# A change to a kernel

A Trainium2 kernel in raw Bass. Each change is traced through the code before it is run; then its result is given, and at the end why.

## The inputs

From the reference program:

~~~python
D_MODEL = 1024
BATCH = 1
SEQ = 512
DEPTH = 2
GRID_W = 64
CTX_LEN = 256
HEAD_DIM = 64
GQA_Q_HEADS = 8
GQA_KV_HEADS = 2
GQA_GROUP = GQA_Q_HEADS // GQA_KV_HEADS
DIFF_HEADS = 4
DIFF_V_DIM = 2 * HEAD_DIM
CONV_CH = 512
CONV_WIDTH = 31
D_FF = -(-8 * D_MODEL // (3 * 256)) * 256
Q_BLOCK = 128
ROPE_THETA = 10000.0
EPS = 1e-6
ATTN_SCALE = HEAD_DIM ** -0.5
GQA_Q_W = GQA_Q_HEADS * HEAD_DIM
GQA_KV_W = GQA_KV_HEADS * HEAD_DIM
DIFF_QK_W = DIFF_HEADS * 2 * HEAD_DIM
DIFF_V_W = DIFF_HEADS * DIFF_V_DIM
CONV_IN_W = 2 * CONV_CH
IN_WIDTHS = (GQA_Q_W, GQA_KV_W, GQA_KV_W, DIFF_QK_W, DIFF_QK_W, DIFF_V_W, CONV_IN_W)
D_IN = sum(IN_WIDTHS)
IN_OFFSETS = tuple(int(v) for v in np.cumsum(IN_WIDTHS)[:-1])
N_BRANCH = 3
kernel_name = "hybrid_gqa_diffattn_conformer_prefix_dit"
~~~

The reference program's inputs, by name, type and shape:

~~~text
x: float32 [1, 512, 1024]
c: float32 [1, 1024]
ctx: float32 [1, 256, 1024]
c_ctx: float32 [1024]
w_mod: float32 [2, 1024, 6144]
b_mod: float32 [2, 6144]
g_norm1: float32 [2, 1024]
w_in: float32 [2, 1024, 3328]
w_gate: float32 [2, 1024, 3072]
b_gate: float32 [2, 3072]
g_q_gqa: float32 [2, 64]
g_k_gqa: float32 [2, 64]
g_q_diff: float32 [2, 64]
g_k_diff: float32 [2, 64]
lambda_q1: float32 [2, 64]
lambda_k1: float32 [2, 64]
lambda_q2: float32 [2, 64]
lambda_k2: float32 [2, 64]
g_subln: float32 [2, 128]
w_dw: float32 [2, 31, 512]
b_dw: float32 [2, 512]
g_conv_ln: float32 [2, 512]
b_conv_ln: float32 [2, 512]
w_a: float32 [2, 512, 1024]
w_b: float32 [2, 512, 1024]
w_c: float32 [2, 512, 1024]
w_out: float32 [2, 1024, 1024]
g_norm2: float32 [2, 1024]
w_ffn_in: float32 [2, 1024, 5632]
w_ffn_out: float32 [2, 2816, 1024]
~~~

## The kernel

This version passes the check below. Parts that the changes do not touch are left out, as marked.

~~~python
from contextlib import ExitStack, contextmanager
import math
import numpy as np
import concourse.bass as bass
from concourse import mybir
F32 = mybir.dt.float32
F32R = mybir.dt.float32r
ALU = mybir.AluOpType
ACT = mybir.ActivationFunctionType
AX_X = mybir.AxisListType.X
P = 128
D = 1024
KC = D // P
DEPTH = 2
LAT, CTX = 512, 256
TOK = LAT + CTX
# ... lines 17 to 20 left out
CONV_CH, TAPS = 512, 31
CC = CONV_CH // P
PAD = TAPS // 2
TAPS4 = 8
UW = PAD + LAT + PAD + CTX + PAD + 1
D_FF = 2816
FC = D_FF // P
HEADS = 8
FILL = {
# ... lines 30 to 37 left out
GROUPS = [(0, 8), (8, 8), (16, 6)]
SLOTS, STAGES = 3, 2
EARLY = 4
AHEAD = [(1, 2, 3), (1, 2, 3, 4)]
LIGHT = [(0, 2), (0, 0), (0, 2), (5, 0)]
# ... lines 43 to 53 stand in the diff
V_BGATE = V_G + DEPTH * 2 * KC * 2
V_GQK = V_BGATE + DEPTH * 24
V_GSUB = V_GQK + DEPTH * 4
V_BDW = V_GSUB + DEPTH
V_GLN = V_BDW + DEPTH * CC
V_BLN = V_GLN + DEPTH * CC
V_LAM = V_BLN + DEPTH * CC
VECS = V_LAM + DEPTH * 4 * HEAD
# ... lines 62 to 66 left out
    def at(self, name, off=0):
        v = self.n.get(name, 0) + off
        for i, per in self.loops:
            if per.get(name):
                v = i * per[name] + v
        return v
# ... lines 73 to 84 left out
def merge_order(l):
    half = lambda q, here=True: [("mod", q, None)] if l == 0 and here else []
    mod = half(0) + half(1)
    order = [("gate", 0, j) for j in range(EARLY)]
    for b in range(2):
        for j in range(KC):
            here = b == 0 and j >= EARLY
            order += half(0, here) + ([("gate", b, j)] if b or j >= EARLY else [])
            order += half(1, here) + [("branch", b, j)]
    if l == 0:
        order += mod + [("gate", 2, 1)] + mod + [("gate", 2, 2)] + mod + [("gate", 2, 3)] + mod
    else:
        order += [("gate", 2, j) for j in AHEAD[l]]
    order += [("gate", 2, 0)]
    for j in range(KC):
# ... lines 100 to 107 stand in the diff
        w += [KC * P] * 26
# ... lines 109 to 117 stand in the diff
        return [(a, LAT - a, 0), (LAT, a + n - LAT, 1)]
    return [(a, n, 0 if a < LAT else 1)]
def build(nc, xT, vecs, consts, wdw, w_mod, w_in, w_gate, w_br, w_out, w_fi, w_fo, out):
    x_next = nc.dram_tensor("x_next", (P, KC, LAT), F32).ap()
    with ExitStack() as ctx:
        def sb(name, shape, dt):
            return ctx.enter_context(nc.sbuf_tensor(name, shape, dt))
        sems = {}
        def S(name):
            if name not in sems:
                sems[name] = ctx.enter_context(nc.semaphore("s_" + name))
            return sems[name]
# ... lines 130 to 133 left out
        WHI = sb("WHI", [P, SLOTS, KC * P], F32R)
        WLO = sb("WLO", [P, SLOTS, KC * P], F32R)
        STG = sb("STG", [P, STAGES, KC * P], F32)
        X = sb("X", [P, KC, TOK], F32)
        M = sb("M", [P, KC * TOK], F32)
        U = sb("U", [P, CC * UW], F32)
        G = sb("G", [P, TOK], F32)
        T = sb("T", [P, TOK], F32)
        R = sb("R", [P, TOK], F32)
        V = sb("V", [P, V_LAM], F32)
        K = sb("K", [P, CONSTS], F32)
        WDW = sb("WDW", [P, DEPTH, CC, 4 * TAPS4], F32)
        MOD = sb("MOD", [P, DEPTH, 6, KC, 2], F32)
        A = sb("A", [P, DEPTH, 2, KC, 2], F32)
        SCX = sb("SCX", [P, 4 * KC + P - 4], F32R)
# ... lines 149 to 154 stand in the diff
        RLN = sb("RLN", [P, 2], F32)
        v4 = lambda t, o, a, b: t[:, o:o + a * b].rearrange("p (a b) -> p a b", b=b)
        cat = lambda t, k, n=TOK: v4(t, k * n, 1, n)[:, 0, :]
        QB = RB[:, 0:4 * TOK].rearrange("p (b s t) -> p b s t", b=2, s=2)
        KB = RB[:, 4 * TOK:8 * TOK].rearrange("p (b s t) -> p b s t", b=2, s=2)
        VB = RB[:, 8 * TOK:12 * TOK].rearrange("p (b s k d) -> p b s k d", b=2, s=2, k=6)
        PT = RB[:, 12 * TOK:16 * TOK].rearrange("p (s k q) -> p s k q", s=2, k=6)
        PTS = [[PT[:, s] for s in range(2)],
               [v4(RB, o * TOK, 6, 256) for o in (6, 10)]]
# ... lines 164 to 166 left out
        MOD1 = MOD[:, :, :, :, :].rearrange("p l a k s -> p (l a k s)")
        MM = M[:, 0:KC * TOK].rearrange("p (k t) -> p k t", k=KC)
        PR = M[:, 0:4 * TOK].rearrange("p (n t) -> p n t", n=4)
        XG = M[:, 4 * TOK:6 * TOK].rearrange("p (n t) -> p n t", n=2)
        XS = M[:, 6 * TOK:8 * TOK].rearrange("p (n t) -> p n t", n=2)
        OSQ, ORS = T[:, 512:768], T[:, 0:512].rearrange("p (n q) -> p n q", n=2)
        MROW = [R[0:4, 64 + MOD_GROUP * i:64 + MOD_GROUP * (i + 1)] for i in range(2)]
        FROW = [G[0:2, 16 + 256 * i:16 + 256 * (i + 1)] for i in range(2)]
# ... lines 175 to 181 stand in the diff
        ps = lambda n, w: ctx.enter_context(nc.psum_tensor(n, [P, w], F32))
        acc = [ps("acc0", 512), ps("acc1", 512)]
        aux = [ps("aux0", 512), ps("aux1", 512)]
        sco = [ps("sco0", 1024), ps("sco1", 1024)]
# ... lines 186 to 207 left out
        def next_tiles(l, j):
            wide, slim = ranges(l, True), ranges(l, False)
# ... lines 210 to 213 left out
        def slot_ends(l, j):
            fill, done, out, total = FILL[l, kind_of(j)], 0, [], 0
            ends = [(name, r, r == len(rngs) - 1) for name, rngs in next_tiles(l, j) for r in range(len(rngs))]
            for n in fill:
                total += n
                out.append(ends[done:total // KC])
                done = total // KC
            assert done == len(ends) and total == KC * done
            return out
        def last_slots(l, j):
            return {name: s for s, ends in enumerate(slot_ends(l, j)) for name, _, last in ends if last}
        def glu_count(l, j):
            pieces = [len(stream_pieces(0, n_tok(k))) for k in range(DEPTH)]
# ... lines 227 to 234 stand in the diff
            return dict(tile=2, acc=2 * nr(l))
        def madds(l, b, j):
            return 1 + sum(2 * KC * nr(k) for k in range(l)) + ((b - 1) * KC + j + 1) * nr(l)
        def ahead_store(l, j, a, w):
            if l:
                return X[:, AHEAD[l].index(j), a:a + w]
            o = CC * XW + AHEAD[l].index(j) * n_tok(l) + a
# ... lines 242 to 246 left out
        def wait_read(eng, c, kind, *backs):
            for back in backs:
                b, n = c.pair(kind, -back)
                eng.wait_ge(S(f"{kind}_free{b}"), n + 2)
# ... lines 251 to 273 left out
        at = {}
# ... lines 275 to 278 left out
        def _(sp):
            c = Counts(banks)
            def tile(src, n):
                t = c.at("tile")
                s = t % STAGES
                for h, (a, w) in enumerate(halves(n)):
                    if t >= STAGES:
                        sp.wait_ge(S("w_split"), 2 * (t - STAGES) + h + 1)
                        if h == 0 and tile_width[t - STAGES] < tile_width[t]:
# ... lines 288 to 293 stand in the diff
            sp.dma_start(V[:, :], vecs[:, 0:V_LAM]).then_inc(S("vecs"), 16)
            sp.dma_start(LAMS, vecs[:, V_LAM:VECS]).then_inc(S("lams"), 16)
            sp.dma_start(K[:, K_ONES:CONSTS], consts[:, K_ONES:CONSTS]).then_inc(S("consts"), 16)
            first_groups(0)
            sp.dma_start(X[:, :, :], xT).then_inc(S("x"), 16)
            for i in range(1, MOD_FIRST // 2):
                first_groups(i)
            mods = 2 * MOD_FIRST
            for l in range(DEPTH):
                for t in [0, 2, 1, 3, *range(4, 10)]:
                    tile(w_in[l, t], KC * P)
                    if l and t == 3:
                        sp.wait_ge(S("x_done"), l)
                        sp.dma_start(x_next, X[:, :, 0:LAT]).then_inc(S("saved"), 16)
                    if l == 0 and t == 2:
                        sp.dma_start(K[:, 0:K_ONES], consts[:, 0:K_ONES]).then_inc(S("angles"), 16)
                        sp.dma_start(WDW[:, :, :, 0:TAPS], wdw).then_inc(S("wdw"), 16)
# ... lines 311 to 313 left out
                for kind, b, j in merge_order(l):
# ... lines 315 to 321 left out
                    if kind == "branch" and (b, j) == (2, KC - 1):
                        sp.wait_ge(S("madd"), madds(l, 2, AHEAD[l][-1]))
                        sp.wait_ge(S("c_split"), CC * (l + 1))
                        if l:
                            sp.wait_ge(S("saved"), 16)
                for j in c.repeat(sp, 4, per_out(l)):
# ... lines 328 to 330 left out
                    if l == 0:
                        sp.dma_start(X[:, ks, :], xT[:, ks, :]).then_inc(S(f"x_back{j}"), 16)
                    else:
                        sp.dma_start(X[:, ks, 0:LAT], x_next[:, ks, :]).then_inc(S(f"x_back{j}"), 16)
# ... lines 335 to 349 stand in the diff
            sp.wait_ge(S("stored"), 16 * KC)
        @block.gpsimd
        def _(pool):
            c = Counts(banks)
            def split(n):
                t = c.at("tile")
                s, g = t % SLOTS, t % STAGES
                for h, (a, w) in enumerate(halves(n)):
                    pool.wait_ge(S("w_hi"), 2 * t + h + 1)
                    nc.gpsimd.tensor_tensor(WLO[:, s, a:a + w], STG[:, g, a:a + w], WHI[:, s, a:a + w].bitcast(F32),
                                            ALU.subtract).then_inc(S("w_split"), 1)
                c.step("tile")
            nc.gpsimd.memset(EC[:, 0:1], EPS).then_inc(S("ec"), 1)
            nc.gpsimd.memset(EC[:, 1:2], HEAD * EPS).then_inc(S("ec"), 1)
# ... lines 364 to 375 stand in the diff
                    for s in range(2):
# ... lines 377 to 390 stand in the diff
            c = Counts(banks)
            mod_halves = Counts(banks)
# ... lines 393 to 401 left out
            def close_acc(mm, b):
                mm.then_inc(S("acc_full"), 1)
# ... lines 404 to 412 left out
            def close_aux(mm):
                mm.then_inc(S("aux_full"), 1)
# ... lines 415 to 417 left out
            def wait_free(kind, *uses):
                for u in uses:
                    b, n = banks[kind][u]
                    pe.wait_ge(S(f"{kind}_free{b}"), n + 2)
# ... lines 422 to 427 left out
            def tile(kn, moving, rngs, ready=None, between=None, name=None, where=None, gate=False):
                s = c.at("tile") % SLOTS
                where = where or (len(rngs) - 1, kn // 2)
                for n, (a, w) in enumerate(rngs):
                    dst = open_aux() if gate else open_acc()
                    for k in range(kn):
                        if n == 0 and k in (0, kn // 2):
                            wait_half(k // (kn // 2))
                        if ready and n == 0:
                            pe.wait_ge(S(ready[0]), ready[1] + k + 1)
                        if between and (n, k) == where:
                            between()
                        mm = product(dst[:, 0:w], WHI[:, s, k * P:(k + 1) * P], WLO[:, s, k * P:(k + 1) * P],
                                     moving(0, k)[:, a:a + w], moving(1, k)[:, a:a + w], k == 0, k == kn - 1)
                    at[name, n] = c.at("aux" if gate else "acc")
                    if gate:
                        close_aux(mm)
                    else:
                        close_acc(mm, acc.index(dst))
                tile_end.append(("aux_full", c.at("aux")) if gate else ("acc_full", c.at("acc") + 1))
                c.step("tile")
            def tile_pair(rngs, others, ready, name, other, sem="h_ready", lag=0):
# ... lines 450 to 452 left out
                for step in range(KC + lag):
                    for n, k in enumerate((step, step - lag)):
# ... lines 455 to 461 left out
                        for i, (dst, (a, w)) in enumerate(zip(odsts, others) if n else zip(dsts, rngs)):
                            mm = product(dst[:, 0:w], WHI[:, s, k * P:(k + 1) * P], WLO[:, s, k * P:(k + 1) * P],
# ... lines 464 to 473 left out
            def normed(s, k):
                return H[:, s, k, :]
            def mid(s, k):
# ... lines 477 to 479 left out
            def branch_tile(l, b, j, between=None):
                tile(CC, lambda s, k: PAIR[:, HOME[4 * (b % 2) + k], s, :], ranges(l, False), name=(l, b, j, "br"),
                     ready=("bsplit", 8 * l + 4 * b) if b < 2 else ("c_split", CC * l), between=between)
            def mod_groups(l, k):
                for _ in range(k if l == 0 else 0):
                    mod_half(0)
                    mod_half(1)
            def turn_pending():
                while c.at("turn") < c.at("mod"):
                    turn_mod()
# ... lines 490 to 496 left out
            def tile_chunks(name, rngs):
                s = c.at("tile") % SLOTS
                for n, (a, w) in enumerate(rngs):
                    dst = open_acc()
                    for k in range(KC):
                        if n == 0 and k in (0, KC // 2):
                            wait_half(k // (KC // 2))
                        mm = product(dst[:, 0:w], WHI[:, s, k * P:(k + 1) * P], WLO[:, s, k * P:(k + 1) * P],
# ... lines 505 to 512 left out
            def mod_half(q):
                g = c.at("mod")
                if q == 0 and g >= 2:
                    pe.wait_ge(S("mod_row"), g)
                s = c.at("tile") % SLOTS
                row = 512 * (g % 2)
                for k in range(4):
                    if k % 2 == 0:
                        wait_half(k // 2)
                    for w in (WHI, WLO):
                        mm = nc.tensor.matmul(sco[0][:, row:row + MOD_GROUP], SCX[:, 4 * (4 * q + k):4 * (4 * q + k) + P],
                                              w[:, s, k * MOD_GROUP:(k + 1) * MOD_GROUP],
                                              start=(q == k == 0 and w is WHI), stop=(q == 1 and k == 3 and w is WLO))
                mm.then_inc(S("mod_full"), 1)
                mod_halves.step("mod")
                tile_end.append(("mod_full", mod_halves.at("mod") + 1))
                c.step("tile")
                c.step("mod", q)
            def turn_mod():
                g = c.at("turn")
                c.step("turn")
                pe.wait_ge(S("mod_row"), g + 2)
                pe.wait_ge(S("mod_sum"), g + 1)
                pe.sem_inc(S("pe_turn"), 1)
# ... lines 537 to 542 stand in the diff
                    at[name, i] = c.at("aux")
                    close_aux(nc.tensor.matmul(open_aux()[:, 0:w], BLOCK, XS[:, p, a:a + w], start=True, stop=True))
            def turn_v(name, uses):
# ... lines 546 to 552 left out
            def scores(l, g, j, q, k0):
# ... lines 554 to 557 left out
                for a, w, o in ([(0, LAT, 0), (LAT, CTX, LAT)] if k0 == 0 else [(LAT, CTX, 0)]):
                    for n, (x, y) in enumerate(((0, 0), (0, 1), (1, 0))):
                        for m in range(2):
                            h = slice(m * HEAD, m * HEAD + HEAD)
                            mm = nc.tensor.matmul(sco[m][:, o:o + w], QB[h, j % 2, x, q:q + P], KB[h, kv, y, a:a + w],
                                                  start=n == 0, stop=n == 2)
                            if n == 2 and (k0 or a):
                                mm.then_inc(S(f"scored{m}"), 1)
# ... lines 566 to 576 left out
            def weigh(name, j, g, k0, turned):
                kv = kv_buffer(j)
                wait_free("aux", *turned)
                dst = open_acc()
                for k in range(k0, 6):
                    mm = product(dst[:, 0:256], VB[:, kv, 0, k, :], VB[:, kv, 1, k, :],
# ... lines 583 to 589 left out
            def attention(l):
# ... lines 591 to 596 left out
                def slot(j, s):
                    for _ in range(FILL[l, kind_of(j + 1)][s]):
# ... lines 599 to 603 left out
                    if s == ends["q"] + 1:
                        head_sums(0, n, (l, j + 1, "qs"), uses("q"))
                    if j + 1 >= 4 and s == ends["k"] + 1:
# ... lines 607 to 612 stand in the diff
                        chunks = project(j + 1)
                    after = items[g + 1] if g + 1 < len(items) else None
                    if after:
# ... lines 616 to 657 left out
            def first_rows(n):
# ... lines 659 to 661 left out
                for k in range(KC):
                    mm = nc.tensor.matmul(sco[0][0:2, 512 * (n % 2):512 * (n % 2) + MOD_GROUP], SC[:, k, :],
                                          FIRST[:, 2 * n + k // 4, k % 4 * MOD_GROUP:(k % 4 + 1) * MOD_GROUP],
                                          start=k == 0, stop=k == KC - 1)
                mm.then_inc(S("f_full"), 1)
# ... lines 667 to 681 left out
                for m in {1: (0, 1), 3: (2, 3), 6: (4, 5), 7: (6, 7)}.get(n, ()):
                    first_turn(m)
# ... lines 684 to 690 stand in the diff
                if paired(l, 0):
                    tile_pair(wide, slim, 2 * KC * l, (l, 0, "k"), (l, 0, "q"))
                    tile(KC, normed, wide, name=(l, 0, "v"), where=(0, KC // 2),
                         between=lambda: head_sums(1, TOK, (l, 0, "ks"), uses("k", wide)))
                    head_sums(0, n, (l, 0, "qs"), uses("q", slim), "aux")
                else:
                    tile(KC, normed, wide, ready=("h_ready", 2 * KC * l), name=(l, 0, "k"))
                    tile(KC, normed, slim, name=(l, 0, "q"), between=lambda: head_sums(1, TOK, (l, 0, "ks"), uses("k", wide)))
                    tile(KC, normed, wide, name=(l, 0, "v"), between=lambda: head_sums(0, n, (l, 0, "qs"), uses("q", slim)))
                tile(KC, normed, slim, name=(l, 0, "a"), between=lambda: turn_v((l, 0, "vt"), uses("v", wide)))
# ... lines 701 to 738 left out
                turn_pending()
                at["merged", l] = dict(c.n)
                tile_pair(slim, slim, KC * l, (l, "out", 0), (l, "out", 1), "msplit", 3)
                for _ in range(2, KC):
                    tile(KC, normed, slim)
                norm(l, 1, n)
                for g, (k0, m) in enumerate(GROUPS):
# ... lines 746 to 766 stand in the diff
            split = Counts(banks)
            def wait_acc():
# ... lines 769 to 779 left out
            def hi():
                t = split.at("tile")
                if t == len(tile_width):
                    return
                s, g, n = t % SLOTS, t % STAGES, tile_width[t]
                if t >= SLOTS:
                    name, value = tile_end[t - SLOTS]
                    act.wait_ge(S(name), value)
                for h, (a, w) in enumerate(halves(n)):
                    act.wait_ge(S(f"w_load{g}_{h}"), t // STAGES * 16 + 16)
                    nc.scalar.activation(WHI[:, s, a:a + w], STG[:, g, a:a + w], ACT.Copy).then_inc(S("w_hi"), 1)
                split.step("tile")
            def fn(dst, src, f, sem=None, **kw):
# ... lines 793 to 804 left out
            def evac_norm(l, p, use, a, w, g, kind="acc"):
                b = take(use) if kind == "acc" else take_aux(use)
                src = (acc if kind == "acc" else aux)[b][:, 0:w]
                gain = V_GQK + 4 * l + g
                fn(XG[:, p, a:a + w], src, ACT.Identity, scale=V[:, gain:gain + 1], bias=EC[:, 2:3], sem="xgw")
                fn(XS[:, p, a:a + w], src, ACT.Square, sem=f"{kind}_free{b}")
            def norm_factor(name, n, is_q):
# ... lines 812 to 814 left out
                for i, (a, w) in enumerate(halves(n)):
                    u = at[name, i]
                    b = take_aux(u)
                    fn(R[:, a:a + w], aux[b][:, 0:w], ACT.Ln, scale=1.0 if is_q else 1.0 / HEAD,
                       bias=EC[:, 1:2] if is_q else EC[:, 0:1], sem=f"aux_free{b}")
# ... lines 820 to 874 left out
            def conv_bias(l, ch):
                if l == 0:
                    act.wait_ge(S("bsplit"), min(ch + 2, 4) + (ch == 3))
                fn(XC(l, ch), like(l, COS) if l else U[:, 0:conv_width(l)], ACT.Identity, scale=EC[:, 2:3],
                   bias=V[:, V_BDW + CC * l + ch:V_BDW + CC * l + ch + 1], sem="cbias")
            def attention(l):
                items = attention_items(l)
                n = n_tok(l)
                def slot(j, s):
# ... lines 884 to 896 left out
                    gain = 0 if j < 4 else 2
# ... lines 898 to 969 left out
            def mod_row():
                g = c.at("mod")
                if g >= 2:
                    act.wait_ge(S("mod_turned"), g)
                act.wait_ge(S("mod_full"), c.at("modt", 2) + 1)
                fn(MROW[g % 2], sco[0][0:4, 512 * (g % 2):512 * (g % 2) + MOD_GROUP], ACT.Copy, sem="mod_row")
                c.step("mod")
                c.step("modt", 2)
# ... lines 978 to 980 left out
            def square_out(l, j, n):
                for i in range(nr(l)):
                    kind = "aux" if j else "acc"
# ... lines 984 to 1077 left out
            act.sem_inc(S("mod_row"), 1)
# ... lines 1079 to 1101 left out
            for l in range(DEPTH):
                wide, slim = ranges(l, True), ranges(l, False)
# ... lines 1104 to 1128 left out
                for b in range(2):
                    for j in range(KC):
                        mods = l == 0 and b == 0 and j >= EARLY
# ... lines 1132 to 1149 left out
                slim = ranges(l, False)
# ... lines 1151 to 1215 left out
                for j in range(KC):
                    hi()
# ... lines 1218 to 1221 left out
                    if j != 1:
                        c.step("acc", nr(l))
# ... lines 1224 to 1245 stand in the diff
                                act.wait_ge(S(f"aux_free{bb}"), m_ + 2)
                            else:
# ... lines 1248 to 1251 left out
                    squares = l < DEPTH - 1 and g == len(GROUPS) - 1
                    if squares:
# ... lines 1254 to 1263 stand in the diff
        @block.vector
        def _(dve):
            c = Counts(banks)
# ... lines 1267 to 1275 left out
            def tt(dst, a, b, op):
                return nc.vector.tensor_tensor(dst, a, b, op)
            def rope(p, uses, kind="acc"):
                for u in uses:
                    b, n = banks[kind][u]
                    dve.wait_ge(S(f"{kind}_free{b}"), n + 2)
# ... lines 1282 to 1284 left out
                tt(G[:, 0:LAT], G[:, 0:LAT], SIN, ALU.mult).then_inc(S("rope"), 1)
                tt(XG[:, p, 0:LAT], XG[:, p, 0:LAT], COS, ALU.mult).then_inc(S("rope"), 1)
                c.step("rope", 2)
                dve.wait_ge(S("rope"), c.at("rope"))
                tt(XG[:, p, 0:LAT], XG[:, p, 0:LAT], G[:, 0:LAT], ALU.add).then_inc(S("rope2"), 1)
                c.step("rope2")
            def normed(p, n):
# ... lines 1292 to 1294 left out
                tt(XG[:, p, 0:n], XG[:, p, 0:n], R[:, 0:n], ALU.mult).then_inc(S("y"), 1)
                c.step("y")
            def normed_lo(dst, p, n):
                c.step("qhi")
                dve.wait_ge(S("qhi"), c.at("qhi"))
                tt(dst[:, 1, 0:n], XG[:, p, 0:n], dst[:, 0, 0:n].bitcast(F32), ALU.subtract).then_inc(S("qk"), 1)
            def values_lo(name, kv):
                for i in range(2):
                    b, _ = banks["aux"][at[name, i]]
# ... lines 1304 to 1313 left out
            def turned_lo(name, dst, col, k0):
                for i in range(2 if k0 == 0 else 1):
                    b, _ = banks["aux"][at[name, i]]
# ... lines 1317 to 1359 left out
            def tap_order(l):
                head = sum(sum(t) for tiles in HEAD_TAPS[l].values() for t in tiles) if l else 0
                order = [divmod(i, TAPS) for i in range(head)]
# ... lines 1363 to 1441 left out
            def mod_group(g):
# ... lines 1443 to 1445 left out
                src = v4(sco[1], 0, 2, 4)
                bias = V[:, bass.ds(g * 4 + V_BMOD, 4)].rearrange("p (k s) -> p k s", s=2)
# ... lines 1448 to 1453 stand in the diff
                tt(MOD1[:, g * 4:g * 4 + 4], sco[1][:, 512 * (n % 2):512 * (n % 2) + 4], V[:, V_BMOD + g * 4:V_BMOD + g * 4 + 4],
                   ALU.add).then_inc(S("f_sum"), 1)
            def first_gain(i):
                ks = slice(2 * i, 2 * i + 2)
                dve.wait_ge(S("f_sum"), 2 * i + 2)
                nc.vector.scalar_tensor_tensor(A[:, 0, 0, ks, :], MOD[:, 0, SC1, ks, :], 1.0, v4(V, V_G, KC, 2)[:, ks, :],
                                               ALU.add, ALU.mult).then_inc(S("f_gain"), 1)
            def gained(l, k, j, n):
                for a, w, s in norm_parts(n):
# ... lines 1463 to 1465 left out
                    nc.vector.scalar_tensor_tensor(MM[:, j, a:a + w], X[:, j, a:a + w], A[:, l, k, j, s:s + 1], R[:, a:a + w],
                                                   ALU.mult, ALU.mult).then_inc(S("ngm"), 1)
            def gained_lo(l, k, j, n):
                pieces = norm_parts(n)
                for i, (a, w, s) in enumerate(pieces):
                    c.step("ngh")
                    dve.wait_ge(S("ngh"), c.at("ngh"))
                    sh = MOD[:, l, SH1 if k == 0 else SH2, j, s:s + 1]
                    nc.vector.scalar_tensor_tensor(H[:, 1, j, a:a + w], MM[:, j, a:a + w], sh, H[:, 0, j, a:a + w].bitcast(F32),
                                                   ALU.add, ALU.subtract).then_inc(S("h_ready" if i == len(pieces) - 1 else "h_part"), 1)
# ... lines 1476 to 1481 stand in the diff
                    c.step("mod_gain")
                    dve.wait_ge(S("mod_gain"), c.at("mod_gain"))
# ... lines 1484 to 1488 left out
                def lo(j):
                    c.step("nhi")
                    dve.wait_ge(S("nhi"), c.at("nhi"))
                    tt(H[:, 1, j, 0:n], MM[:, j, 0:n], H[:, 0, j, 0:n].bitcast(F32), ALU.subtract).then_inc(S("h_ready"), 1)
# ... lines 1493 to 1505 left out
                for j in range(1, KC):
                    tt(MM[:, j, 0:n], X[:, j, 0:n], R[:, 0:n], ALU.mult).then_inc(S("ntm"), 1)
# ... lines 1508 to 1518 left out
            def residual(l, j, rngs, part, paired=False):
                for i, (a, w) in enumerate(rngs):
# ... lines 1521 to 1526 left out
                    kind, src = ("aux", aux[b]) if paired else ("acc", acc[b])
                    ps_ = stream_pieces(a, w)
                    for k, (s, m, st) in enumerate(ps_):
                        nc.vector.scalar_tensor_tensor(
                            X[:, j, s:s + m], src[:, s - a:s - a + m], MOD[:, l, part, j, st:st + 1],
                            X[:, j, s:s + m], ALU.mult, ALU.add).then_inc(S(f"{kind}_free{b}" if k == len(ps_) - 1 else "xpart"), 1)
# ... lines 1533 to 1542 left out
            tt(SCX4[:, :, 2:4], SC[:, :, :], SCX4[:, :, 0:2].bitcast(F32), ALU.subtract).then_inc(S("scx"), 1)
            for l in range(DEPTH):
                for m in range(2):
                    o = (l * 4 + m * 2) * HEAD
                    tt(G[:, 512 + (2 * l + m) * HEAD:512 + (2 * l + m + 1) * HEAD], LAMS[:, o:o + HEAD], LAMS[:, o + HEAD:o + 2 * HEAD], ALU.mult).then_inc(S("lam_mul"), 1)
            dve.wait_ge(S("lam_mul"), 4)
            for i in range(4):
                nc.vector.tensor_reduce(LM[:, i:i + 1], G[:, 512 + i * HEAD:512 + (i + 1) * HEAD], AX_X, ALU.add).then_inc(S("lam"), 1)
            dve.wait_ge(S("lam_exp"), 1)
            for l in range(DEPTH):
                init = 0.8 - 0.6 * math.exp(-0.3 * l)
                tt(LM[:, 12 + l:13 + l], LM[:, 9 + 2 * l:10 + 2 * l], LM[:, 8 + 2 * l:9 + 2 * l], ALU.subtract).then_inc(S("lam_sub"), 1)
                dve.wait_ge(S("lam_sub"), l + 1)
# ... lines 1556 to 1561 stand in the diff
                dve.wait_ge(S("nsq"), c.at("nsq"))
                own("nadd", tt(T[:, :], T[:, :], MM[:, i, :], ALU.add))
            for i in range(2):
                first_sum(2 * i)
                first_sum(2 * i + 1)
                first_gain(i)
            for l in range(DEPTH):
# ... lines 1569 to 1574 stand in the diff
                    dve.wait_ge(S("wdw_zero"), 1)
                rope(1, [at[(l, 0, "k"), r] for r in range(len(wide))])
                normed(1, TOK)
                normed_lo(KB[:, 0, :, :], 1, TOK)
                rope(0, [at[(l, 0, "q"), r] for r in range(len(slim))], "aux" if paired(l, 0) else "acc")
                normed(0, n)
# ... lines 1581 to 1583 left out
                def merge(b, j):
                    for r, (a, w) in enumerate(slim):
# ... lines 1586 to 1598 left out
                        if b == 0:
                            tt(MM[:, j, a:a + w], gate, acc[bank][:, 0:w], ALU.mult).then_inc(S(f"acc_free{bank}"), 1)
                        else:
                            dve.wait_ge(S("madd"), c.at("madd") + 1)
                            tt(T[:, a:a + w], gate, acc[bank][:, 0:w], ALU.mult).then_inc(S(f"acc_free{bank}"), 1)
                            dve.wait_ge(S(f"acc_free{bank}"), before + 2)
                            tt(MM[:, j, a:a + w], MM[:, j, a:a + w], T[:, a:a + w], ALU.add).then_inc(S("madd"), 1)
                            c.step("madd")
                def mod_groups(upto):
                    while c.at("mod") < upto:
                        mod_group(MOD_FIRST + c.at("mod"))
                def merged_lo(k):
                    c.step("mhi")
                    dve.wait_ge(S("mhi"), c.at("mhi"))
                    tt(H[:, 1, k, 0:n], MM[:, k, 0:n], H[:, 0, k, 0:n].bitcast(F32), ALU.subtract).then_inc(S("msplit"), 1)
# ... lines 1614 to 1617 left out
                        mod_groups(at["turned", l, b, j])
# ... lines 1619 to 1624 left out
                tt(sum_, XC(l, 0), XC(l, 1), ALU.add).then_inc(S("lad"), 1)
                c.step("lad")
                for ch in (2, 3):
                    dve.wait_ge(S("lad"), c.at("lad"))
                    tt(sum_, sum_, XC(l, ch), ALU.add).then_inc(S("lad" if ch == 2 else "lsum"), 1)
                    if ch == 2:
                        c.step("lad")
                mod_groups(at["turned", l, "mean"])
                means = [banks["acc"][at["conv", l, 0, i]] for i in range(2)]
                for ch in range(CC):
                    for i, (a, w) in enumerate(conv_halves(l)):
# ... lines 1636 to 1640 left out
                        ins.then_inc(S(f"acc_free{b_}" if ch == CC - 1 else "lc0" if i == 0 else "lcen"), 1)
# ... lines 1642 to 1644 left out
                for ch in range(1, CC):
                    dve.wait_ge(S("lsq"), CC * l + ch + 1)
# ... lines 1647 to 1651 left out
                mod_groups(at["turned", l, "root"])
                dve.wait_ge(S("lrs"), l + 1)
                for ch in range(CC):
                    tt(XC(l, ch), XC(l, ch), like(l, U[:, UW:UW + w0]), ALU.mult).then_inc(S("lnx"), 1)
                for ch in range(CC):
                    for s, o, m in conv_pieces(0, n):
                        c.step("chi")
                        dve.wait_ge(S("chi"), c.at("chi"))
# ... lines 1660 to 1668 stand in the diff
                        for k in range(4):
                            merged_lo(k)
                    merge(2, j)
                mod_groups(at["merged", l]["turn"])
# ... lines 1673 to 1675 left out
                for j in range(KC):
                    dve.wait_ge(S(f"x_back{j // 2}"), 16 * (l + 1))
                    residual(l, j, slim, GT1, paired=j == 1)
                    if j:
                        add_square(j - 1, n)
                all_evacuated()
# ... lines 1682 to 1688 stand in the diff
                            if (g, f) == (0, 0):
                                b_, before = banks["acc"][at[(l, "up", 0), i]]
                                dve.wait_ge(S(f"acc_free{b_}"), before + 2)
                                u = at[(l, "up", 1), i]
# ... lines 1693 to 1695 left out
                                tt(T[:, a:a + w], G[:, a:a + w], aux[b_][:, 0:w], ALU.mult).then_inc(S(f"aux_free{b_}"), 1)
                            else:
# ... lines 1698 to 1700 left out
                                tt(T[:, a:a + w], G[:, a:a + w], acc[b_][:, 0:w], ALU.mult).then_inc(S(f"acc_free{b_}"), 1)
                            c.step("midh")
                            dve.wait_ge(S("midh"), c.at("midh"))
# ... lines 1704 to 1712 stand in the diff
                            for back in range(1, len(slim) + 1):
                                wait_read(dve, c, "acc", back)
# ... lines 1715 to 1717 left out
def kernel(**inputs):
# ... lines 1719 to 1728 left out
    order = cols(512) + cols(640)
# ... lines 1730 to 1738 left out
    w_mod = np.ascontiguousarray(a["w_mod"].reshape(DEPTH, 2, 4, P, MOD_GROUPS, MOD_GROUP).transpose(0, 4, 1, 3, 2, 5)
# ... lines 1740 to 1777 left out
~~~

## The check

Each version is built for the chip and then run in the instruction-level simulator with its race detector on. The run must end, and the outputs must be finite and agree with the reference within bounds. A version can fail by a data race, a semaphore race, a deadlock, NaN or inf, wrong values, a read of memory that it has not written, or a refusal by the build. The simulator fills memory that was never written with NaN and refuses most reads of bytes that still belong to an earlier tile.

## Change 1, to the kernel above

~~~diff
--- before.py
+++ after.py
@@ -43,11 +43,18 @@
 HEAD_TAPS = [{7: [(0, 0), (0, 0), (0, 0), (0, 3), (0, 6), (0, 6)]},
              {4: LIGHT, 5: LIGHT, 6: LIGHT, 7: [(0, 3), (0, 3), (0, 4), (0, 4)]}]
 MERGE_TAPS = [[3] * 4 + [9] + [8] * 11, [1] * 4 + [7] * 7 + [6] * 5]
-MOD_OUT = [8, 6, 0]
 MOD_GROUP = 256
 MOD_GROUPS = 6 * D // MOD_GROUP
 MOD_FIRST = 2 * D // MOD_GROUP
 SH1, SC1, GT1, SH2, SC2, GT2 = range(6)
+LATER = [(0, GT2), (1, SH1), (1, SC1), (1, GT1), (1, SH2), (1, SC2), (1, GT2)]
+STREAMS = [2, 2, 2, 1, 1, 1, 1]
+RAWS = len(LATER) * KC
+RAW_UP = [[0, 2, 2, 2, 2, 2, 2, 2], [2] * 8, [2] * 6]
+RAW_DOWN = [[1] * 8, [1] * 6 + [0, 0], [0] * 8]
+TURN_UP = {(0, 6): 0, (1, 2): 2, (1, 6): 3}
+TURN_DOWN = {(0, 4): 1}
+RAW_SLOTS = 3
 V_C = 0
 V_BMOD = V_C + KC * 2
 V_G = V_BMOD + DEPTH * 6 * KC * 2
@@ -100,8 +107,6 @@
         order += ([("gate", 2, j)] if j and j not in AHEAD[l] else []) + [("branch", 2, j)]
         order += mod if j and j not in AHEAD[l] else []
     return order
-def mod_out(l, g, j):
-    return l == 0 and j < MOD_OUT[g]
 def weight_tiles():
     w = []
     for l in range(DEPTH):
@@ -109,9 +114,7 @@
         w += [CC * P if kind == "branch" else KC * P for kind, _, _ in merge_order(l)]
         w += [KC * P] * KC
         for g, (_, n) in enumerate(GROUPS):
-            w += [KC * P] * ((4 * n - 2 * (g == 0)) if l == 0 else 2 * n)
-            for j in range(KC):
-                w += ([KC * P] if mod_out(l, g, j) else []) + [n * P]
+            w += [KC * P] * (2 * n) + [n * P] * KC
     return w
 def stream_pieces(a, n):
     if a < LAT < a + n:
@@ -149,6 +152,7 @@
         NEGLAM = sb("NEGLAM", [P, DEPTH], F32)
         GS = sb("GS", [P, DEPTH], F32)
         EC = sb("EC", [P, 4], F32)
+        SC = sb("SC", [P, KC, 2], F32)
         NM = sb("NM", [P, 4], F32)
         L = sb("L", [P, 4], F32)
         RL = sb("RL", [P, 4], F32)
@@ -175,7 +179,9 @@
         first = [g for i in range(MOD_FIRST // 2) for g in (i, i + MOD_FIRST // 2)]
         LAMS = U[:, 0:VECS - V_LAM]
         SCX4 = SCX[:, 0:4 * KC].rearrange("p (k s) -> p k s", s=4)
-        SC = v4(G, 0, KC, 2)
+        RAW = [M[:, D * i:D * (i + 1)] for i in range(RAW_SLOTS)]
+        GV = [[t[:, o + D * i:o + D * (i + 1)] for i in range(n)]
+              for (t, o), n in zip(((M, 3 * D), (U, 0), (M, 3 * D), (M, 5 * D), (U, 0), (U, D), (U, 2 * D)), STREAMS)]
         LM = R[:, 16:32]
         COS, SIN = K[:, K_COS:K_COS + LAT], K[:, K_SIN:K_SIN + LAT]
         ONES, BLOCK, IDENT = (K[:, o:o + P] for o in (K_ONES, K_BLOCK, K_ID))
@@ -227,8 +233,14 @@
             return 4 * sum(pieces[:l]) + max(0, j - 4) * pieces[l]
         def qk_count(l, j):
             return 13 * l + (2 + j if j < 4 else 5 + 2 * (j - 3))
-        def mod_here(l, g, f):
-            return l == 0 and (g or f) > 0
+        def raws(l, counts, g, i):
+            order = [(a, b) for a in range(len(GROUPS)) for b in [("up", f) for f in range(GROUPS[a][1])] + [("down", j) for j in range(KC)]]
+            table = {"up": RAW_UP, "down": RAW_DOWN}
+            done = sum(table[kind][a][b] for a, (kind, b) in order[:order.index((g, (counts, i)))])
+            return range(done, done + table[counts][g][i]) if l == 0 else range(0)
+        def turned_cols(n):
+            o = 512 * (n // 2 % 2)
+            return sco[n % 2][:, o:o + 2 * KC].rearrange("p (k s) -> p k s", s=2)
         def paired(l, j):
             return j == 0
         def per_out(l):
@@ -288,6 +300,16 @@
                             sp.wait_ge(S("w_split"), 2 * (t - STAGES) + 2)
                     sp.dma_start(STG[:, s, a:a + w], src[:, a:a + w]).then_inc(S(f"w_load{s}_{h}"), 16)
                 c.step("tile")
+            def raw(i):
+                n, k = divmod(i, KC)
+                l, part = LATER[n]
+                g = l * MOD_GROUPS + part * 4
+                if i < RAW_SLOTS:
+                    sp.wait_ge(S("h_ready"), 2 * KC)
+                else:
+                    sp.wait_ge(S("gv"), 2 * (i - RAW_SLOTS + 1))
+                src = w_mod[g:g + 4, k // 4, :, k % 4 * MOD_GROUP:(k % 4 + 1) * MOD_GROUP].rearrange("g p c -> p g c")
+                sp.dma_start(RAW[i % RAW_SLOTS].rearrange("p (g c) -> p g c", g=4), src).then_inc(S(f"raw{i % RAW_SLOTS}"), 16)
             def first_groups(i):
                 for n in (2 * i, 2 * i + 1):
                     sp.dma_start(FIRST[:, 2 * n:2 * n + 2, :], w_mod[first[n]].rearrange("q p d -> p q d")).then_inc(S(f"f_load{n}"), 16)
@@ -335,15 +357,13 @@
                 for g, (k0, n) in enumerate(GROUPS):
                     for f in range(n):
                         for s in range(2):
-                            if mod_here(l, g, f):
-                                tile(w_mod[mods // 2, s], KC * P)
-                                mods += 1
                             tile(w_fi[l, f * 2 + (2 * k0 + s)], KC * P)
+                        for i in raws(l, "up", g, f):
+                            raw(i)
                     for j in range(KC):
-                        if mod_out(l, g, j):
-                            tile(w_mod[mods // 2, j % 2], KC * P)
-                            mods += 1
                         tile(w_fo[l, j][:, k0 * P:(k0 + n) * P], n * P)
+                        for i in raws(l, "down", g, j):
+                            raw(i)
             for j in range(KC):
                 sp.wait_ge(S("x_out"), j + 1)
                 sp.dma_start(out[:, j, :], X[:, j, 0:LAT]).then_inc(S("stored"), 16)
@@ -364,12 +384,16 @@
             nc.gpsimd.memset(EC[:, 2:3], 0.0).then_inc(S("ec"), 1)
             nc.gpsimd.memset(WDW[:, :, :, TAPS:4 * TAPS4], 0.0).then_inc(S("wdw_zero"), 1)
             nc.gpsimd.memset(SCX[:, :].bitcast(F32), 0.0).then_inc(S("scx_zero"), 1)
+            nc.gpsimd.memset(MOD[:, 1, :, :, :], 0.0).then_inc(S("mod_zero"), 1)
             nc.gpsimd.memset(T[:, :], 0.0).then_inc(S("t_zero"), 1)
             pool.wait_ge(S("lam_mul"), 4)
             nc.gpsimd.memset(U[:, :], 0.0).then_inc(S("u_zero"), 1)
             for l in range(DEPTH):
-                for _ in range(26):
+                for t in range(26):
                     split(KC * P)
+                    if l and t == 2:
+                        pool.wait_ge(S("col_full"), len(LATER))
+                        nc.gpsimd.memset(U[:, :], 0.0).then_inc(S("u_zero"), 1)
                 for kind, _, _ in merge_order(l):
                     split(CC * P if kind == "branch" else KC * P)
                 for _ in c.repeat(pool, 4, per_out(l)):
@@ -377,14 +401,9 @@
                         split(KC * P)
                 for g, (k0, n) in enumerate(GROUPS):
                     for f in range(n):
-                        if mod_here(l, g, f):
-                            split(KC * P)
-                            split(KC * P)
                         for s in range(2):
                             split(KC * P)
                     for j in range(KC):
-                        if mod_out(l, g, j):
-                            split(KC * P)
                         split(n * P)
         @block.tensor
         def _(pe):
@@ -537,6 +556,15 @@
                 for k in range(2):
                     t = nc.tensor.transpose(sco[1][:, 4 * k:4 * k + 4], MROW[g % 2][:, k * P:(k + 1) * P], IDENT[0:4, 0:4])
                 t.then_inc(S("mod_turned"), 1)
+            def turn_cols(n):
+                pe.wait_ge(S("gv"), 2 * KC * (n + 1))
+                if n >= 4:
+                    pe.wait_ge(S("col_sum"), n - 3)
+                for k in range(KC):
+                    for s in range(STREAMS[n]):
+                        mm = nc.tensor.matmul(turned_cols(n)[:, k, s:s + 1], GV[n][s][:, k * P:(k + 1) * P], ONES[:, 0:1],
+                                              start=True, stop=True)
+                mm.then_inc(S("col_full"), 1)
             def head_sums(p, n, name, uses, kind="acc"):
                 wait_free(kind, *uses)
                 for i, (a, w) in enumerate(halves(n)):
@@ -607,6 +635,8 @@
                         head_sums(1, TOK, (l, j + 1, "ks"), uses("k"))
                     if j + 1 >= 4 and s == ends["v"] + 1:
                         turn_v((l, j + 1, "vt"), uses("v"))
+                if l:
+                    pe.wait_ge(S("col_sum"), len(LATER))
                 scores(l, 0, *items[0][0:1], *items[0][2:4])
                 for g, (j, i, q, k0) in enumerate(items):
                     if i == 0:
@@ -684,7 +714,10 @@
             pe.wait_ge(S("scx"), 1)
             for l in range(DEPTH):
                 if l:
+                    turn_cols(4)
                     norm(l, 0, TOK)
+                    turn_cols(5)
+                    turn_cols(6)
                 wide, slim = ranges(l, True), ranges(l, False)
                 n = n_tok(l)
                 uses = lambda t, rngs: [at[(l, 0, t), r] for r in range(len(rngs))]
@@ -746,21 +779,17 @@
                     for f in range(m):
                         if (g, f) == (0, 0):
                             tile_pair(slim, slim, 2 * KC * l + KC, (l, "up", 0), (l, "up", 1))
-                            at["turned", l, "up", g, f] = c.at("turn")
                             continue
+                        if l == 0 and (g, f) in TURN_UP:
+                            if g == 0:
+                                pe.wait_ge(S("mod_sum"), 1 + c.at("turn"))
+                            turn_cols(TURN_UP[g, f])
                         for s in range(2):
-                            if mod_here(l, g, f):
-                                mod_half(s)
-                            tile(KC, normed, slim, between=turn_pending if s == 0 else None)
-                        at["turned", l, "up", g, f] = c.at("turn")
-                    if g == len(GROUPS) - 1:
-                        turn_pending()
+                            tile(KC, normed, slim)
                     for j in range(KC):
-                        if mod_out(l, g, j):
-                            mod_half(j % 2)
-                        tile(m, mid, slim, ready=("mid_chunks", 1 + FC * l + k0) if j % 2 == 0 else None,
-                             between=turn_pending if j % 2 == 0 else None)
-                        at["turned", l, "down", g, j] = c.at("turn")
+                        if l == 0 and (g, j) in TURN_DOWN:
+                            turn_cols(TURN_DOWN[g, j])
+                        tile(m, mid, slim, ready=("mid_chunks", 1 + FC * l + k0) if j == 0 else None)
         @block.scalar
         def _(act):
             c = Counts(banks)
@@ -1224,22 +1253,13 @@
                 norm(l, 1, n)
                 for g, (k0, m) in enumerate(GROUPS):
                     for f in range(m):
-                        mods = mod_here(l, g, f)
                         hi()
-                        if mods:
-                            hi()
                         for i, (a, w) in enumerate(slim):
                             bb, m_ = c.pair("acc", -1 if l else -2)
                             act.wait_ge(S(f"acc_free{bb}"), m_ + 2)
                             b_ = wait_acc()
                             fn(G[:, a:a + w], acc[b_][:, 0:w], ACT.Silu, sem=f"acc_free{b_}")
-                            if mods and i == 0:
-                                hi()
-                        if mods:
-                            hi()
-                            mod_row()
-                        else:
-                            hi()
+                        hi()
                         for i, (a, w) in enumerate(slim):
                             if (g, f) == (0, 0):
                                 bb, m_ = banks["aux"][at[(l, "up", 1), i]]
@@ -1254,10 +1274,9 @@
                         exp_set()
                     for j in range(KC):
                         hi()
-                        if mod_out(l, g, j):
-                            hi()
-                            if j % 2:
-                                mod_row()
+                        if squares and j == 1:
+                            act.wait_ge(S("gv"), 2 * RAWS)
+                            act.wait_ge(S("col_full"), 4)
                         if squares and j:
                             square(l, j - 1, TOK)
                         c.step("acc", nr(l))
@@ -1448,6 +1467,28 @@
                 tt(dst, src[:, :, 0:2], bias, ALU.add).then_inc(S("mod_part"), 1)
                 dve.wait_ge(S("mod_part"), c.at("mod"))
                 tt(dst, src[:, :, 2:4], dst, ALU.add).then_inc(S("mod_sum"), 1)
+            def weigh_raw(i):
+                n, k = divmod(i, KC)
+                dve.wait_ge(S(f"raw{i % RAW_SLOTS}"), 16 * (i // RAW_SLOTS) + 16)
+                if k == 0 and n in (2, 4):
+                    dve.wait_ge(S("col_full"), n - 1 if n == 2 else 2)
+                w = RAW[i % RAW_SLOTS]
+                for u in range(2):
+                    if STREAMS[n] == 2:
+                        src, dst, gain = w, GV[n][u], SC[:, k, u:u + 1]
+                    else:
+                        src, dst, gain = w[:, 512 * u:512 * (u + 1)], GV[n][0][:, 512 * u:512 * (u + 1)], SC[:, k, 0:1]
+                    if k == 0:
+                        nc.vector.tensor_scalar(dst, src, gain, None, ALU.mult).then_inc(S("gv"), 1)
+                    else:
+                        dve.wait_ge(S("gv"), 2 * (i - 1) + u + 1)
+                        nc.vector.scalar_tensor_tensor(dst, src, gain, dst, ALU.mult, ALU.add).then_inc(S("gv"), 1)
+            def col_sum(n):
+                l, part = LATER[n]
+                dve.wait_ge(S("col_full"), n + 1)
+                dst = MOD[:, l, part, :, 0:STREAMS[n]]
+                bias = V[:, V_BMOD:V_G].rearrange("p (l a k s) -> p l a k s", l=DEPTH, a=6, s=2)[:, l, part, :, 0:STREAMS[n]]
+                tt(dst, turned_cols(n)[:, :, 0:STREAMS[n]], bias, ALU.add).then_inc(S("col_sum"), 1)
             def first_sum(n):
                 g = first[n]
                 dve.wait_ge(S("f_turned"), n + 1)
@@ -1476,6 +1517,8 @@
             def norm(l, k, n):
                 if (l, k) != (0, 0):
                     dve.wait_ge(S("mod_sum"), c.at("mod") + 1)
+                    if l:
+                        dve.wait_ge(S("col_sum"), 7 if k else 3)
                     nc.vector.scalar_tensor_tensor(
                         A[:, l, k, :, :], MOD[:, l, SC1 if k == 0 else SC2, :, :], 1.0,
                         v4(V, V_G + (2 * l + k) * KC * 2, KC, 2), ALU.add, ALU.mult).then_inc(S("mod_gain"), 1)
@@ -1556,6 +1599,7 @@
                 nc.vector.tensor_scalar(NEGLAM[:, l:l + 1], LM[:, 12 + l:13 + l], -init, None, ALU.add).then_inc(S("lam_neg"), 1)
                 nc.vector.tensor_scalar(GS[:, l:l + 1], V[:, V_GSUB + l:V_GSUB + l + 1], 1.0 - init, None, ALU.mult).then_inc(S("lam_neg"), 1)
             dve.wait_ge(S("lam_neg"), 4)
+            dve.wait_ge(S("mod_zero"), 1)
             dve.wait_ge(S("t_zero"), 1)
             for i in range(KC):
                 c.step("nsq")
@@ -1569,6 +1613,9 @@
                 wide, slim = ranges(l, True), ranges(l, False)
                 n = n_tok(l)
                 norm(l, 0, TOK)
+                if l:
+                    for i in (4, 5, 6):
+                        col_sum(i)
                 if l == 0:
                     dve.wait_ge(S("angles"), 16)
                     dve.wait_ge(S("wdw"), 16)
@@ -1660,9 +1707,6 @@
                         last = s + m == n
                         tt(like(l, PAIR[:, HOME[ch], 1, s:s + m]), XC_piece(l, ch, o, m),
                            like(l, PAIR[:, HOME[ch], 0, s:s + m]).bitcast(F32), ALU.subtract).then_inc(S("c_split" if last else "clo"), 1)
-                if l == 0:
-                    dve.wait_ge(S("c_split"), CC * (l + 1))
-                    nc.vector.memset(U[:, :], 0.0).then_inc(S("u_zero"), 1)
                 for j in range(KC):
                     mod_groups(at["turned", l, 2, j])
                     if j == KC - 1:
@@ -1682,7 +1726,6 @@
                 norm(l, 1, n)
                 for g, (k0, m) in enumerate(GROUPS):
                     for f in range(m):
-                        mod_groups(at["turned", l, "up", g, f])
                         c.step("acc", nr(l))
                         for i, (a, w) in enumerate(slim):
                             name = "mid_chunks" if i == len(slim) - 1 else "mid_half"
@@ -1704,9 +1747,18 @@
                             ins = tt(BR[:, 1, f, a:a + w], T[:, a:a + w], BR[:, 0, f, a:a + w].bitcast(F32), ALU.subtract)
                             ins.then_inc(S(name), 1)
                             c.step(name)
+                        for i in raws(l, "up", g, f):
+                            weigh_raw(i)
+                        if l == 0 and (g, f) in TURN_UP:
+                            col_sum(TURN_UP[g, f])
+                    if g == 0:
+                        dve.wait_ge(S("col_sum"), 7 if l else 1)
                     for j in range(KC):
-                        mod_groups(at["turned", l, "down", g, j])
+                        if l == 0 and (g, j) in TURN_DOWN:
+                            col_sum(TURN_DOWN[g, j])
                         residual(l, j, slim, GT2)
+                        for i in raws(l, "down", g, j):
+                            weigh_raw(i)
                         if j and l < DEPTH - 1 and g == len(GROUPS) - 1:
                             add_square(j - 1, TOK)
                         if l == DEPTH - 1 and g == len(GROUPS) - 1:
~~~

### Trace

1. Hunks in order.
   - Constants: `MOD_OUT` removed; `LATER` (7 parts), `STREAMS`, `RAWS` = 56, raw and turn tables, three raw slots added.
   - `weight_tiles`: MLP modulation tiles dropped.
   - `SC` moves from G to its own 64 bytes per partition. `RAW` = M[0:3D]; `GV` lies in M[3D:6D] and U[0:3D].
   - Helpers `raws` and `turned_cols` (sco banks). `mod_here` dropped.
   - SP: `raw(i)` DMAs, semaphores raw0..2, gv, h_ready.
   - Pool: zeroes MOD[:,1] (mod_zero); clears U in layer 1 after split t=2.
   - PE: `turn_cols`, col_full, a col_sum wait before scores; MLP mod halves removed; `ready` only at j==0.
   - ACT: mod hi/mod_row calls removed; gv and col_full waits before the squares.
   - DVE: `weigh_raw`, `col_sum`, new waits; U memset removed.

2. Are all modulation groups still produced? First groups: MOD_FIRST = 8, so SH1 and SC1 of layer 0. `merge_order(0)` gives 4 groups at b=0, j=4..7, then 4 `mod`, then 4 at j=4..7 of branch 2: 12, so groups 8..19 (GT1, SH2, SC2). `LATER` starts at (0, GT2), group 20, and ends with layer 1. Nothing is missing or doubled.

3. Table sums. RAW_UP: 14 + 16 + 12 = 42. RAW_DOWN: 8 + 6 + 0 = 14. Total 56 = RAWS. Both SP and DVE use `raws`, in the same order.

4. Contents of a raw block. `w_mod` is transposed to (l, group, q, p, 4, 256), so `w_mod[g:g+4, k // 4, :, k % 4 * MOD_GROUP...]` holds rows k·128+p and 1024 columns. The product with `SC[:, k, u]`, summed over k, leaves a per-partition sum; the matmul against `ONES[:, 0:1]` sums partitions. The bias view `(l a k s)` equals the old flat g*4 layout. The value in ONES is in lines left out; its name and the separate 1/HEAD scaling beside BLOCK suggest 1.0.

5. Sizes. M is 6144 columns = 6D: RAW 0..3D, GV[0] and GV[2] 3D..5D, GV[3] 5D..6D. UW = 814, so U has 3256 columns ≥ 3072. All F32, start partition 0, hence legal scalar_tensor_tensor inputs. In `col_sum` only one tensor input is PSUM, as the Trainium skill's PSUM page requires.

6. Does the first raw overwrite a live MM? `sp.wait_ge(S("h_ready"), 2 * KC)` = 16: eight from norm(0,0), eight from norm(0,1). Each increment follows the DVE's last read of that MM chunk, and DVE had waited for ACT's high part. The overwrite is ordered.

7. Raw slot reuse. raw(3) waits gv ≥ 2, both streams of raw 0 weighed; raw(55) waits 2·53 = 106, raw 52 done. DVE waits `16 * (i // RAW_SLOTS) + 16`: raw 0 at 16, raw 28 in slot 1 at 160, raw 55 in slot 1 at 304. A slot never has two DMAs in flight, so the DMA page's shared-semaphore hazard cannot arise.

8. Same-engine read after write: the VectorE page says DRAIN does not protect this. For k>0, `2 * (i - 1) + u + 1` is precisely the increment of the preceding write to that dst. For i=1, u=0 it is 1; for i=55, u=1 it is 110. Right.

9. GV reuse against PE reads. n=2 at k=0 waits col_full ≥ 1 (GV[0] read). n=4 waits col_full ≥ 2 (GV[1] read), which covers n=5 as well, on the same queue. n=3 and n=6 use fresh columns. U's earlier layer-0 users: DVE waited chi before its last low parts, so ACT has finished.

10. Do turns come after their raws? `turn_cols(n)` waits gv 16(n+1).
    - n=0 at up (0,6): 8 raws done after f=4.
    - n=1 at down (0,4): raw 15 weighed at j=1.
    - n=2 at (1,2): 22 before group 1, so 24 after f=0.
    - n=3 at (1,6): 32 after f=4.
    - n=4..6 in layer 1: all 56 done.
    
    DVE's `col_sum` stands at the same f or j, after PE's turn could run. No cycle here.

11. Can SP's gv wait starve the weight stream? Raws 2,3 at f=2 wait raw 0, weighed at the end of DVE's f=1. Tiles of f=3 follow. DVE's f=1 needs ACT's midh, issued after ACT's second hi of f=1. If hi runs two tiles ahead, that call is f=2's second tile, loaded before raws 2,3: free. If three ahead, it would be f=3's first tile and would lock. The initial hi calls are left out. The printed old order favours two: hi, hi, first range, hi, second range, hi, mod_row. With two, the fourth hi waits for the half that mod_row reads, and no hi before the first range's `wait_acc` waits for both ranges of its own tile. This remains the main open point.

12. With two ahead, further trips: f=7's second hi is down tile 1, after raw 14, which waits raw 11 (f=6). Group 1, f=0's first hi is f=1's first tile, after raw 23, which waits raw 20 (down j=6). Group 2, f=5's first hi is down tile 0, after raw 55, which waits raw 52 (f=4). Each is already done.

13. PSUM banks. Turns use sco0 bank 0, sco1 bank 0, sco0 bank 1, sco1 bank 1, then repeat. n=4,5,6 wait col_sum 1,2,3, the reads of n=0,1,2. Turn 0 waits mod_sum 1+12, releasing the DVE's mod reads; the last turn_mod waited mod_row 13, releasing ACT's. Concurrent DVE reads are in another bank. Repeated start=True clears bits, not data, by the PSUM page, so earlier columns stay readable. In layer 1 scores wait col_sum 7.

14. Squares write M in group 2, down, j≥1. ACT first waits gv 112 and col_full 4: all RAW reads, GV writes and the M reads of n=0..3. Those need nothing later from ACT.

15. MOD reads. GT2 of layer 0: DVE waits col_sum 1 before residual. norm(1,0) waits 3 (SH1, SC1); norm(1,1) waits 7. GT1 of layer 1 in the out residual has no direct wait, but PE waited col_sum 7 before scores and DVE later waits on PE results, so it is ordered. Single-stream parts leave stream 1 at Pool's zero, ordered by mod_zero, so the gain A is finite. Layer 1's gated residuals use LAT only.

16. Pool's layer-1 clear waits col_full 7 after split 2. PE's turns 5 and 6 follow only norm(1,0) and need no weight tile, so Pool is released. u_zero reaches 2 as before, and glu tiles come after that. The u_zero wait itself is left out.

17. Removed pieces. The old `at["turned", ...]` entries for up and down have no remaining printed reader. `ready` at j==0 waits for all m chunks before later j, so nothing is lost.

18. Weighing: no printed fault. The riskiest new access is the raw DMA into M; `sp.wait_ge(S("h_ready"), 2 * KC)` and the gv wait close its race. The remaining doubt is a deadlock through hi's lookahead. Forecast: it passes.

Verdict before the run: it passes the check (chance of passing: 77 in 100).

### Result

The version passed the check. It also gave the right result on a Trainium2 chip.

## Why change 1 passed

A near version read memory that it had not written, or went out of bounds:

~~~text
RuntimeError: Attempt to read data for sbuf tensor MOD (id: 21) accessed memory that's partially uninitialized
~~~

From that version to this one:

~~~diff
--- before.py
+++ after.py
@@ -385,4 +385,5 @@
             nc.gpsimd.memset(WDW[:, :, :, TAPS:4 * TAPS4], 0.0).then_inc(S("wdw_zero"), 1)
             nc.gpsimd.memset(SCX[:, :].bitcast(F32), 0.0).then_inc(S("scx_zero"), 1)
+            nc.gpsimd.memset(MOD[:, 1, :, :, :], 0.0).then_inc(S("mod_zero"), 1)
             nc.gpsimd.memset(T[:, :], 0.0).then_inc(S("t_zero"), 1)
             pool.wait_ge(S("lam_mul"), 4)
@@ -1599,4 +1600,5 @@
                 nc.vector.tensor_scalar(GS[:, l:l + 1], V[:, V_GSUB + l:V_GSUB + l + 1], 1.0 - init, None, ALU.mult).then_inc(S("lam_neg"), 1)
             dve.wait_ge(S("lam_neg"), 4)
+            dve.wait_ge(S("mod_zero"), 1)
             dve.wait_ge(S("t_zero"), 1)
             for i in range(KC):
~~~

The narrow place is `STREAMS = [2, 2, 2, 1, 1, 1, 1]`. For GT1, SH2, SC2 and GT2 of layer 1, `col_sum` writes only `MOD[:, l, part, :, 0:STREAMS[n]]`, which is stream 0. In layer 1, `norm(l, 1, n)` still forms its gain from `MOD[:, l, SC1 if k == 0 else SC2, :, :]`, both streams. Stream 1 of SC2 therefore has a reader but no column sum behind it.

The line that keeps this right is `nc.gpsimd.memset(MOD[:, 1, :, :, :], 0.0)`. The near version lacks it and `dve.wait_ge(S("mod_zero"), 1)`, and stopped with `sbuf tensor MOD` "partially uninitialized". The message names no instruction; the SC2 gain read is the likely one.

The wait does a second job: it stands before every DVE `col_sum`, so the Pool zeros cannot land over finished sums. No run of a version with the memset but no wait is shown.

The filled half reaches A as a finite gain. Layer 1's second norm covers only the latent stream, whose index is 0, so the zero changes no output. The deciding rule, that every byte read by a VectorE instruction such as this gain must have been written, comes from the check and the message.

The trace in hindsight. Step 15 decided it: "Single-stream parts leave stream 1 at Pool's zero, ordered by mod_zero, so the gain A is finite." That is the very difference from the near version.

Step 11 has a false statement: "Raws 2,3 at f=2 wait raw 0". Only raw 3 waits `gv` ≥ 2; raw 2 is below `RAW_SLOTS` and waits `h_ready`. Its conclusion stands.

Step 4 guessed the value of ONES, step 11 the lookahead of `hi`, and step 16 left the reader of `u_zero` unseen. The pass shows that this build does not lock and that its values agree; the chip run also gave the right result.

To carry over. When a change narrows what a producer writes, such as one stream instead of two, check every reader that still takes the full slice, and look for an initial write ordered before both the narrow writes and that read.
